# A change to a kernel

A Trainium2 kernel in Tile. Each change is traced through the code before it is run; then its result is given, and at the end why.

## The inputs

From the reference program:

~~~python
D_MODEL = 1024
BATCH = 1
SEQ = 1024
DEPTH = 2
MIX_WIDTH = D_MODEL
GM_GROUPS = 4
GM_CH = MIX_WIDTH // 2 // GM_GROUPS
GM_CHUNK = 128
GM_WIDTH = GM_GROUPS * GM_CH
ATT_HEADS = 8
ATT_HD = MIX_WIDTH // 2 // ATT_HEADS
ATT_WIDTH = ATT_HEADS * ATT_HD
DILATED_PATTERNS = ((128, 1), (512, 4), (2048, 16))
ATT_BLOCK = 128
DIL_PAD = ATT_BLOCK * 16
IN_EVEN = 2 * GM_WIDTH + 3 * ATT_WIDTH + MIX_WIDTH
RW_HEAD = 64
RW_HEADS = D_MODEL // RW_HEAD
RW_DECAY_LORA = 64
RW_AAA_LORA = 64
RMS_EPS = 1e-6
LNX_EPS = 64e-5
N_EVEN = (DEPTH + 1) // 2
N_ODD = DEPTH // 2
kernel_name = "hybrid_gmlp_dilated_alibi_rwkv7"
_first_inputs = setup_inputs
~~~

The reference program's inputs, by name, type and shape:

~~~text
x: float32 [1, 1024, 1024]
ln_even: float32 [1, 1024]
w_in_even: float32 [1, 1024, 3584]
gm_norm: float32 [1, 4, 128]
gm_ws: float32 [1, 4, 128, 128]
gm_b: float32 [1, 4, 128]
w_out_even: float32 [1, 1024, 1024]
ln_odd: float32 [1, 1024]
rw_mu: float32 [1, 6, 1024]
rw_wr: float32 [1, 1024, 1024]
rw_wk: float32 [1, 1024, 1024]
rw_wv: float32 [1, 1024, 1024]
rw_wg: float32 [1, 1024, 1024]
rw_w0: float32 [1, 1024]
rw_w1: float32 [1, 1024, 64]
rw_w2: float32 [1, 64, 1024]
rw_a0: float32 [1, 1024]
rw_a1: float32 [1, 1024, 64]
rw_a2: float32 [1, 64, 1024]
rw_kk: float32 [1, 1024]
rw_ka: float32 [1, 1024]
rw_rk: float32 [1, 16, 64]
rw_lnw: float32 [1, 1024]
rw_lnb: float32 [1, 1024]
rw_wo: float32 [1, 1024, 1024]
final_norm: float32 [1024]
~~~

## The kernel

This version passes the check below. Parts that the changes do not touch are left out, as marked.

~~~python
import math
from contextlib import ExitStack
import concourse.bass as bass
import concourse.tile as tile
from concourse import mybir
from concourse._compat import with_exitstack
F32 = mybir.dt.float32
F32R = mybir.dt.float32r
I32 = mybir.dt.int32
AF = mybir.ActivationFunctionType
OP = mybir.AluOpType
AX = mybir.AxisListType
S = 1024
D = 1024
P = 128
KT = D // P
NB = S // P
CB = 256
GW = 512
HD = 64
NHD = 16
NC = 16
CH = 64
EPS = 1e-6
BIG = 1e30
C0 = math.exp(-0.5)
MAN = {mybir.EngineType.PE, mybir.EngineType.DVE, mybir.EngineType.Activation}
ENG = {mybir.EngineType.PE, mybir.EngineType.DVE, mybir.EngineType.Activation, mybir.EngineType.Pool}
N4 = 34
LQ = 3
SQ = 5
GELU0 = math.sqrt(2.0 / math.pi)
GELU1 = 0.044715 * GELU0
NY = 4
NA = 6
NT = 4
XD = 6
GR = 9
FT = ((("BK", 3), ("BK", 3), ("BK", 3)), (("Nt", 1), ("tm", 1), ("FX", 1)), (("UV", 3), ("UV", 3), ("UV", 3)))
N2 = 7
# ... lines 41 to 50 stand in the diff
SCAN_END = (
    "Lr1 S0 Fl0 U0 ib2 g1 Fm0 Lr5 Lr2 st0 Y0 keep1 mY0 mY1 g1 W1 ib3 Lr6 uv1 Lr7 Ls5 U1 ic0 Ls2 gx1 lX0 Ls7 st1 "
    "Sb0 Y1 Ls1 Ls6 Fv0 W2 keep2 Fl1 mx0 g4 ma0 g2 mb0 Yd0 Lr0 g2 Pl1 U2 Fm1 Fy0 st2 Fv1 Lr4 Lr3 Fy1 Y2 W3 Ls0 "
    "Ft0 Ls3 U3 Fs0 Y3 R3 Ft1 Pl0 Ls4 Fl2 Fl3 Fm2 Pl7 Fm3 Fv2 Pl3 Fs1 p5 p3 Fy2 Fv3 p4 Fy3 p2 p5 p27 Fl4 S1 Ft2 "
    "Pl4 p2 Pl2 Fl5 Fs2 Pl6 p6 Fm4 Yd1 p5 Fm5 Fv4 Fy4 Ft3 p11 p16 Fs3 Fv5 Fy5 p3 p2 Pn1 Ft4 Pn0 Fs4 p4 p21 Fl7 "
    "Fl6 Fm6 Fm7 Pl5 Fv6 Ft5 p12 p2 Fs5 Fy6 Fv7 p30 Fy7 Po1 Pn2 Pn4 p13 Po2 Ft6 Fs6 Pn3 p14 Ft7 Po0 Po4 p13 Fs7 "
    "p3 p27 Pn5 Pn6 p26 Po6 Po5 Pn7 Po3 Po7")
def order(text):
    for tok in text.split():
        name = tok.rstrip("0123456789")
        yield name, int(tok[len(name):])
def bc(ap, n, p=P):
    return bass.AP(tensor=ap.tensor, offset=ap.offset, ap=[[0, p], [1, n]])
class Ctx:
    def s4(self, shape, dtype, name):
        return self.p4.tile(shape, dtype, name=name, tag="s4", bufs=N4)
    def s2(self, shape, dtype, name):
        return self.p2.tile(shape, dtype, name=name, tag="s2", bufs=N2)
    def bA(self, shape, name):
        return self.ps.tile(shape, F32, name=name, tag="bA", bufs=3)
    def bB(self, shape, name):
        return self.ps.tile(shape, F32, name=name, tag="bB", bufs=1)
    def bC(self, shape, name):
        return self.ps.tile(shape, F32, name=name, tag="bC", bufs=2)
    def bD(self, shape, name):
        return self.ps.tile(shape, F32, name=name, tag="bD", bufs=1)
def split(g, raw, shape, name, sub):
    nc = g.nc
    hi, lo = g.s4(shape, F32R, name + "h"), g.s4(shape, F32R, name + "l")
    nc.scalar.activation(hi, raw, AF.Copy)
    sub.tensor_tensor(lo, raw, hi.bitcast(F32), OP.subtract)
    return hi, lo
def load_half(g, w, c0, i):
    raw = g.s4([P, 4, CB], F32, "wraw")
    g.nc.sync.dma_start(raw, w[i * 512:(i + 1) * 512, c0:c0 + CB].rearrange("(k p) c -> p k c", p=P))
    return raw
def split_wk(g, raws, sub=None):
    return [split(g, raw, [P, 4, CB], "w", sub or (g.nc.vector if i else g.nc.gpsimd)) for i, raw in enumerate(raws)]
def wk(t):
    return (lambda k: t[k // 4][0][:, k % 4, :]), (lambda k: t[k // 4][1][:, k % 4, :])
def load_wk(g, w, c0, sub=None):
    return wk(split_wk(g, [load_half(g, w, c0, i) for i in range(2)], sub))
def load_m(g, w, c0, i):
    raw = g.s4([P, KT, P], F32, "wraw")
    g.nc.sync.dma_start(raw, w[:, c0 + i * P:c0 + (i + 1) * P].rearrange("(k p) c -> p k c", p=P))
    return raw
def split_wm(g, raws, sub=None):
    return [split(g, raw, [P, KT, P], "w", sub or (g.nc.vector if i else g.nc.gpsimd)) for i, raw in enumerate(raws)]
def wm(t):
    return (lambda k, m: t[m][0][:, k, :]), (lambda k, m: t[m][1][:, k, :])
def load_wm(g, w, c0):
    return wm(split_wm(g, [load_m(g, w, c0, i) for i in range(2)]))
def mm3(nc, ps, ah, al, bh, bl):
    n = 0
    for k in range(KT):
        for a, b in ((ah, bh), (ah, bl), (al, bh)):
            nc.tensor.matmul(ps, a(k), b(k), start=(n == 0), stop=(n == 3 * KT - 1))
            n += 1
def token_major(g, x, w, evac, fs=(0, 1)):
    tokens_major(g, x, ((w, evac),), fs)
def tokens_major(g, x, parts, fs=(0, 1), ahead=lambda b, i: None):
    ps = [None] * len(parts)
    for b in range(4 * fs[0], 4 * fs[-1] + 4):
        sl = slice((b % 4) * P, (b % 4 + 1) * P)
        for i, ((wh, wl), evac) in enumerate(parts):
            if b % 2 == 0:
                ps[i] = g.bA([P, 2, CB], "pj")
            ahead(b, i)
            mm3(g.nc, ps[i][:, b % 2, :], lambda k: x[0][k // 2, b // 4][:, k % 2, sl],
                lambda k: x[1][k // 2, b // 4][:, k % 2, sl], wh, wl)
            if b % 2:
                evac(b // 2, ps[i])
def chan_major(g, x, w, evac, fs=(0, 1)):
    wh, wl = w
    for f in fs:
        for m in range(2):
            ps = g.bA([P, 512], "pj")
            mm3(g.nc, ps, lambda k: wh(k, m), lambda k: wl(k, m),
                lambda k: x[0][k // 2, f][:, k % 2, 0:512], lambda k: x[1][k // 2, f][:, k % 2, 0:512])
            evac(m, f, ps)
def rstd(g, ss, scale, eps, n):
# ... lines 132 to 138 left out
    t = g.sm.tile([P, n], F32, name=f"rt{n}")
# ... lines 140 to 161 left out
def even_layer(g, a):
# ... lines 163 to 167 left out
    X = (hh, hl)
    lnb = g.s4([P, D], F32, "lnb")
    junk = g.s4([P, D], F32, "junk")
    xt = [g.s4([P, D], F32, "xt") for _ in range(NB)]
    def load_x(b0, b1):
# ... lines 173 to 179 left out
    def scale(b, n=1):
        for i in range(n):
            sl = slice(i * D // n, (i + 1) * D // n)
            nc.vector.scalar_tensor_tensor(xt[b][:, sl], xt[b][:, sl], rs[b], lnb[:, sl], op0=OP.mult, op1=OP.mult)
    def transposed(b, qs=(0, 1)):
        sl = slice((b % 4) * P, (b % 4 + 1) * P)
        for q in qs:
# ... lines 187 to 189 left out
            for i in range(2):
                h = hh[2 * q + i, b // 4][:, :, sl]
                src = pt[:, 2 * i:2 * i + 2, :]
                nc.scalar.activation(h, src, AF.Copy)
                nc.vector.tensor_tensor(hl[2 * q + i, b // 4][:, :, sl], src, h.bitcast(F32), OP.subtract)
# ... lines 195 to 206 left out
    def ev_qk(c, dram, scale):
        def fn(m, f, ps):
            th = g.s2([P, 512], F32R, "th")
            tl = g.s2([P, 512], F32R, "tl")
            nc.scalar.activation(th, ps, AF.Copy, scale=scale)
            nc.vector.scalar_tensor_tensor(tl, ps, scale, th.bitcast(F32), op0=OP.mult, op1=OP.subtract)
            sl = slice(f * 512, (f + 1) * 512)
            nc.sync.dma_start(dram[2 * c + m][:, 0, sl], th.bitcast(F32))
            nc.sync.dma_start(dram[2 * c + m][:, 1, sl], tl.bitcast(F32))
        return fn
    st = {}
    def ev_va(c):
        st["va"] = [g.s4([P, 4, CB], F32, "va") for _ in range(2)]
        def fn(b2, ps):
            v = st["va"][b2 // 2][:, 2 * (b2 % 2):2 * (b2 % 2) + 2, :]
            gelu2(v, ps, 2)
        return fn
    def spatial(c):
        va = st["va"]
        ss = g.sm.tile([P, NB, 2], F32, name="vss", bufs=1)
        junk = g.s2([P, P], F32, "junk")
# ... lines 228 to 237 left out
        st["sp"] = [g.s4([P, S], F32, "sp") for _ in range(2)]
        for i in range(2):
            gi = 2 * c + i
            for f in range(2):
                ps = g.bA([P, 4, P], "pj")
# ... lines 243 to 246 left out
    def gelu2(o, ps, n):
        t = g.s2([P, 512], F32, "gl").rearrange("p (a b) -> p a b", a=n) if n > 1 else g.s2([P, 512], F32, "gl")
# ... lines 249 to 252 left out
        nc.vector.scalar_tensor_tensor(o, t, 1.0, ps, op0=OP.add, op1=OP.mult)
    def silu2(o, ps):
        nc.scalar.activation(o, ps, AF.Tanh, scale=0.5)
        nc.vector.scalar_tensor_tensor(o, o, 1.0, ps, op0=OP.add, op1=OP.mult)
    def ev_u(c):
        def fn(m, f, ps):
            t = g.s2([P, 512], F32, "ug")
            gelu2(t, ps, 1)
            s = st["sp"][m][:, f * 512:(f + 1) * 512]
            nc.gpsimd.tensor_tensor(s, s, t, OP.mult)
        return fn
    def ev_z(c):
# ... lines 265 to 267 left out
        def fn(m, f, ps):
            if c >= 2:
                silu2(st["z", 2 * c + m - 4][:, f * 512:(f + 1) * 512], ps)
                return
            z = g.s2([P, 512], F32, "zg")
            silu2(z, ps)
            s = st["sp"][m][:, f * 512:(f + 1) * 512]
            (nc.vector if m else nc.gpsimd).tensor_tensor(s, s, z, OP.mult)
            nc.sync.dma_start(g.y_d[f][2 * c + m], s)
        return fn
    def gate(p, ob):
# ... lines 279 to 282 left out
    def W_va(c): return load_wk(g, W, 512 + c * CB)
    def W_q(c): return load_wm(g, W, 1024 + c * CB)
    def W_k(c): return load_wm(g, W, 1536 + c * CB)
    def W_u(c): return load_wm(g, W, c * CB)
    def W_z(c): return load_wm(g, W, 2560 + c * CB)
    plan = list(order(EVEN_PLAN))
    chunks = [t for t in plan if t[0] not in ("h", "s", "c")]
    loader = dict(va=W_va, q=W_q, k=W_k, u=W_u, z=W_z)
# ... lines 291 to 304 left out
    load_x(0, 1)
    nc.sync.dma_start(lnb, bc(a["ln_even"], D))
    wr = [[load_half(g, W, 2048, i) for i in range(2)]]
    load_x(1, 2)
    wr.append([load_half(g, W, 2048 + CB, i) for i in range(2)])
    load_x(2, NB)
# ... lines 311 to 339 left out
    at = None
    obs = {}
    i = 0
    for kind, c in plan:
# ... lines 344 to 355 left out
        for p in list(obs):
            if ("z", p) in st:
                gate(p, obs.pop(p))
    at.close()
def gmlp_consts(g, a):
    nc = g.nc
    g.gmn = g.s2([P, GW], F32, "gmn")
    nc.sync.dma_start(g.gmn, bc(a["gm_norm"], GW))
    g.gmb = g.s2([P, 4, P], F32, "gmb")
    nc.sync.dma_start(g.gmb.rearrange("p g t -> p (g t)"), bc(a["gm_b"], GW))
    ws = g.s2([P, 4, P], F32, "ws")
# ... lines 367 to 370 left out
    g.wsT = g.s2([P, 4, P], F32, "wsT")
    pt = g.bA([P, 4, P], "pj")
# ... lines 373 to 391 left out
        ve.tensor_scalar(cnt, dist, float(P), None, op0=OP.is_le)
# ... lines 393 to 409 left out
class Attention:
# ... lines 411 to 416 left out
    def head(self, h):
# ... lines 418 to 421 left out
        rh, rl = slice(r0, r0 + HD), slice(HD - r0, P - r0)
# ... lines 423 to 441 left out
        for qq in range(S // QW):
            nj = 2 * qq + 2
            ng = (nj + 3) // 4
            pth = [pool.tile([P, 4, QW], F32R, name="pth", bufs=2) for _ in range(ng)]
            ptl = [pool.tile([P, 4, QW], F32R, name="ptl", bufs=2) for _ in range(ng)]
# ... lines 447 to 488 left out
        for f in range(2):
# ... lines 490 to 493 left out
            sl = slice(f * 512, (f + 1) * 512)
            nc.vector.tensor_tensor(ob[:, sl], ob[:, sl], rb.rearrange("p j t -> p (j t)"), OP.mult)
        return ob
def even_out(g, a, hT):
# ... lines 498 to 500 left out
    with tc.tile_pool(name="e3", bufs=2, reuse_waits="tile") as pool:
        ws = [load_wk(g, W, c * CB) for c in range(D // CB)]
# ... lines 503 to 506 left out
        for b in range(NB):
# ... lines 508 to 515 left out
            for c2 in range(2):
                ps = g.bA([P, 2, CB], "pj")
                for i in range(2):
                    wh, wl = ws[2 * c2 + i]
                    mm3(nc, ps[:, i, :], lambda k: yh[:, k], lambda k: yl[:, k], wh, wl)
                cs = slice(c2 * 512, (c2 + 1) * 512)
# ... lines 522 to 535 left out
def odd_params(g, a):
# ... lines 537 to 543 left out
    pp = g.bA([P, 512], "pj")
# ... lines 545 to 560 left out
    g.smask = g.s2([P, 8, CH], F32, "smask")
    nc.vector.memset(g.smask, 1.0)
    nc.vector.memset(g.smask[:, :, 0:1], 0.0)
def lora_weights(g, a):
# ... lines 565 to 572 left out
    return [split(g, t, [P, KT, P], "la", nc.vector) for t in (raw, wm)]
def lora(g, hT, wt, TH, UA):
    nc = g.nc
    for f in range(2):
        ps = g.bA([P, 512], "pj")
        n = 0
        for kk in range(4):
# ... lines 580 to 584 left out
            for i in range(2):
                for (wh, wl), o in ((wt[0], 1), (wt[1], 0)):
                    for x, y in ((wh, hh), (wh, hl), (wl, hh)):
                        nc.tensor.matmul(ps, x[:, 2 * kk + i, :], y[:, i, o:o + 512], start=(n == 0), stop=(n == 47))
                        n += 1
        sl = slice(f * 512, (f + 1) * 512)
        th = g.s2([64, 512], F32, "lth")
        nc.scalar.activation(th, ps[0:64], AF.Tanh)
        nc.scalar.activation(TH[0:64, sl], th, AF.Copy)
        nc.vector.tensor_tensor(TH[64:128, sl], th, TH[0:64, sl].bitcast(F32), OP.subtract)
        nc.scalar.activation(UA[64:128, sl], ps[64:128], AF.Copy)
        nc.vector.tensor_tensor(UA[0:64, sl], ps[64:128], UA[64:128, sl].bitcast(F32), OP.subtract)
def mixed(g, hT, i, fs, x):
    nc = g.nc
    xh, xl = x
    for f in fs:
        for kk in range(4):
            h = g.s4([P, 2, 512], F32R, "xh")
            l = g.s4([P, 2, 512], F32R, "xl")
            for j in range(2):
                k = 2 * kk + j
                t = g.s2([P, 512], F32, "xm")
# ... lines 607 to 612 left out
                nc.scalar.activation(h[:, j], t, AF.Copy)
                (nc.vector if j or not i else nc.gpsimd).tensor_tensor(l[:, j], t, h[:, j].bitcast(F32), OP.subtract)
            xh[kk, f], xl[kk, f] = h, l
def mixed_out(g, hT, i, f, dst):
    nc = g.nc
    for k in range(KT):
        src = hT[k // 2, f][:, k % 2]
        t, h, l = g.s2([P, 512], F32, "xm"), g.s2([P, 512], F32R, "xh"), g.s2([P, 512], F32R, "xl")
        nc.scalar.activation(t, src[:, 1:513], AF.Copy, scale=g.onemu[:, i, k:k + 1])
        nc.vector.scalar_tensor_tensor(t, src[:, 0:512], g.pr[:, i, k:k + 1], t, op0=OP.mult, op1=OP.add)
        nc.scalar.activation(h, t, AF.Copy)
        (nc.vector if k % 2 else nc.gpsimd).tensor_tensor(l, t, h.bitcast(F32), OP.subtract)
        for j, p in enumerate((h, l)):
            nc.sync.dma_start(dst[j][k // 2][:, k % 2], p.bitcast(F32))
class Prep:
    def __init__(self, g, a, pool):
        self.g, self.a, self.pool = g, a, pool
        self.TH = pool.tile([P, S], F32R, name="TH")
        self.UA = pool.tile([P, S], F32R, name="UA")
        self.w2 = {}
    def second(self, p):
        if p not in self.w2:
            g, nc = self.g, self.g.nc
            self.w2 = {p: []}
            for n in ("rw_w2", "rw_a2"):
                raw = self.pool.tile([P, P], F32, name="w2", bufs=1)
                for i in range(2):
                    nc.sync.dma_start(raw[64 * i:64 * i + 64], self.a[n][0][:, p * P:(p + 1) * P])
                hi = self.pool.tile([P, P], F32R, name=n + "h", bufs=2)
                lo = self.pool.tile([P, P], F32R, name=n + "l", bufs=2)
                nc.scalar.activation(hi, raw, AF.Copy)
                nc.vector.tensor_tensor(lo, raw, hi.bitcast(F32), OP.subtract)
                self.w2[p].append((hi, lo))
        return self.w2[p]
    def __call__(self, p, f, pk):
        g, nc, pool = self.g, self.g.nc, self.pool
        sl = slice(f * 512, (f + 1) * 512)
        kk, rk = g.pr[:, 8, p:p + 1], g.pr[:, 10, p:p + 1]
        c3 = lambda t: t.rearrange("p (c t) -> p c t", t=CH)
        ks = pool.tile([P, 512], F32, name="ks", bufs=2)
        nc.scalar.activation(ks, pk, AF.Copy)
        rt = pool.tile([P, 512], F32, name="rl", bufs=2)
        nc.sync.dma_start(rt, g.r_d[p][:, sl])
        pz = g.bB([P, 2, 512], "pz")
        tz = pool.tile([P, 2, 512], F32, name="tz", bufs=2)
        for i, ((wh, wl), src, b) in enumerate(zip(self.second(p), (self.TH, self.UA), (g.w0h, g.a0h))):
            nc.tensor.matmul(pz[:, i], wh, src[:, sl], start=True, stop=False)
            nc.tensor.matmul(pz[:, i], wl, src[:, sl], start=False, stop=True)
            nc.scalar.activation(tz[:, i], pz[:, i], AF.Tanh, bias=b[:, p:p + 1], scale=0.5)
        tw, ta = tz[:, 0], tz[:, 1]
        nc.vector.tensor_scalar(tw, tw, 0.5, 0.5, op0=OP.mult, op1=OP.add)
        L = pool.tile([P, 512], F32, name="L", bufs=2)
        E = tw
        nc.vector.tensor_tensor_scan(L, g.smask.rearrange("p c t -> p (c t)"), tw, 0.0, op0=OP.mult, op1=OP.add)
        nc.scalar.activation(E, L, AF.Exp, scale=-C0)
        nc.scalar.activation(L, L, AF.Exp, scale=C0)
        E3, En = c3(E), c3(L)
        nc.gpsimd.tensor_copy(g.EC[:, p, f * 8:(f + 1) * 8, None], E3[:, :, CH - 1:CH])
        AR = pool.tile([P, 8, 2, CH], F32, name="AR", bufs=2)
        BK = pool.tile([P, 8, 2, CH], F32, name="BK", bufs=2)
        nc.vector.scalar_tensor_tensor(AR[:, :, 0, 1:CH], c3(ks)[:, :, 1:CH], kk, E3[:, :, 0:CH - 1],
                                       op0=OP.mult, op1=OP.mult)
        nc.vector.tensor_scalar(AR[:, :, 0, 0:1], c3(ks)[:, :, 0:1], kk, None, op0=OP.mult)
        (nc.vector if p % 2 else nc.gpsimd).tensor_tensor(AR[:, :, 1, :], c3(rt), E3, OP.mult)
        nc.vector.scalar_tensor_tensor(BK[:, :, 0, :], c3(ta), 1.0, c3(ks), op0=OP.add, op1=OP.mult)
        nc.vector.scalar_tensor_tensor(BK[:, :, 0, :], BK[:, :, 0, :], g.kkn[:, p:p + 1], En, op0=OP.mult, op1=OP.mult)
        nc.vector.tensor_scalar(ta, ta, g.kah[:, p:p + 1], g.kam[:, p:p + 1], op0=OP.mult, op1=OP.add)
        nc.gpsimd.tensor_tensor(ta, ta, ks, OP.mult)
        nc.vector.tensor_tensor(BK[:, :, 1, :], c3(ta), En, OP.mult)
        sq = ks
        nc.scalar.activation(sq, ks, AF.Square, scale=kk)
        nc.vector.scalar_tensor_tensor(ta, rt, rk, ta, op0=OP.mult, op1=OP.mult)
        pss = g.bC([64, 512], "pt")
        nc.tensor.matmul(pss[0:32], g.sel, sq, start=True, stop=True)
        nc.tensor.matmul(pss[32:64], g.sel, ta, start=True, stop=True)
        so = pool.tile([64, 512], F32, name="so", bufs=1)
        nc.vector.tensor_copy(so, pss)
        nc.sync.dma_start(g.ss_d[:, p, sl], so[0:2])
        nc.sync.dma_start(g.bo_d[:, p, sl], so[32:34])
        nc.sync.dma_start(g.A_d[:, f * 8:(f + 1) * 8, p], AR)
# ... lines 693 to 698 stand in the diff
    pool = st.enter_context(tc.tile_pool(name="prep", bufs=1, reuse_waits="tile"))
    prep = Prep(g, a, pool)
    def store(dst, ps, func):
        t = g.s2([P, 512], F32, "rt")
        nc.scalar.activation(t, ps, func)
        nc.sync.dma_start(dst, t)
    def ev_r(c):
        return lambda m, f, ps: store(g.r_d[2 * c + m][:, f * 512:(f + 1) * 512], ps, AF.Copy)
    def ev_k(c):
# ... lines 708 to 714 stand in the diff
                nc.sync.dma_start(g.v_d[(2 * b2 + j) * P:(2 * b2 + j + 1) * P, :, c * P:(c + 1) * P], t[:, j])
        return fn
    plan = []
    for i, n, fn, ld, ev in ((0, "rw_wr", chan_major, load_wm, ev_r), (2, "rw_wk", chan_major, load_wm, ev_k),
                             (3, "rw_wv", token_major, load_wk, ev_v)):
        for c in range(D // CB):
            plan.append((i, a[n][0], fn, ld, ev, c))
    w = load_wm(g, plan[0][1], 0)
    xn = ({}, {})
    mixed(g, hT, 0, (0,), xn)
    lora(g, hT, wt, prep.TH, prep.UA)
    mixed(g, hT, 0, (1,), xn)
    for j, (i, W, fn, ld, ev, c) in enumerate(plan):
        if c == 0:
            x, xn = xn, ({}, {})
        if j + 1 < len(plan):
            nxt = plan[j + 1][3](g, plan[j + 1][1], plan[j + 1][5] * CB)
        else:
            gate = Gate(g, a["rw_wg"][0], xn)
            gate.load(0)
            gate.load(1)
            gate.split(0)
            gate.split(1)
        if j == 9:
            norms(g)
        if j == XD:
            mixed_out(g, hT, 5, 1, g.xg_d)
        if c == 3:
# ... lines 743 to 751 stand in the diff
    st.close()
    g.p2s.close()
    late = st.enter_context(tc.tile_pool(name="scan", bufs=1, reuse_waits="tile"))
    gate.pool = late
    g.s2 = lambda shape, dtype, name: late.tile(shape, dtype, name=name, bufs=1)
    rw = Rwkv(g, late)
    for c in range(2):
        rw.load(c)
    o = Out(g, a, out, late)
    with tc.manual_schedule(engines=ENG | {mybir.EngineType.SP}):
        rw.start(gate)
        for b in range(NB - 2):
            rw.step(b, gate)
    with tc.manual_schedule(engines=ENG | {mybir.EngineType.SP}):
        rw.end(gate, o)
    st.close()
class Gate:
    def __init__(self, g, W, x):
        self.g, self.W, self.x = g, W, x
        self.raw, self.w, self.pool = {}, {}, None
        self.rest = self.pieces()
    def load(self, n):
        g = self.g
        if n < GR:
            raw = g.s4([P, KT, P], F32, "wraw")
        else:
            raw = self.pool.tile([P, KT, P], F32, name="wraw", bufs=1)
        self.raw[n] = raw
        g.nc.sync.dma_start(raw, self.W[:, (n % KT) * P:(n % KT + 1) * P].rearrange("(k p) c -> p k c", p=P))
    def split(self, n):
        nc = self.g.nc
        self.w[n] = split(self.g, self.raw.pop(n), [P, KT, P], "w", nc.vector if n < 2 or n >= KT else nc.gpsimd)
    def load_x(self, kk):
        for j in range(2):
            self.x[j][kk, 1] = t = self.x[j][kk, 0]
            self.g.nc.sync.dma_start(t.bitcast(F32), self.g.xg_d[j][kk])
    def mm(self, n, ps, k):
        nc, f = self.g.nc, n // KT
        (wh, wl), xh, xl = self.w[n], self.x[0][k // 2, f], self.x[1][k // 2, f]
        for i, (u, v) in enumerate(((wh, xh), (wh, xl), (wl, xh))):
            nc.tensor.matmul(ps, u[:, k], v[:, k % 2], start=(k == 0 and i == 0), stop=(k == KT - 1 and i == 2))
    def finish(self, n, ps):
        g, f = self.g, n // KT
        del self.w[n]
        t = g.s2([P, 512], F32, "XT")
        g.nc.scalar.activation(t, ps, AF.Silu)
        g.nc.scalar.dma_start(g.sg_d[n % KT, :, f * 512:(f + 1) * 512], t)
    def pieces(self):
        for n in range(2 * KT):
            ps = self.g.bA([P, 512], "pj")
            for k in range(KT):
                self.mm(n, ps, k)
                if k == KT - 1:
                    self.finish(n, ps)
                yield
def norms(g):
    nc = g.nc
    g.rn = rn = g.consts.tile([P, NB, 32], F32, name="rn")
    for c2 in range(2):
        for e in range(2):
            for b in range(2):
                l0 = ((2 * e + b) * 2 + c2) * 8
                src = bass.AP(tensor=g.ss_d.tensor, offset=g.ss_d.offset + e * KT * S + c2 * 64 + 32 * b,
                              ap=[[S, 8], [128, NB], [1, 32]])
                nc.sync.dma_start(rn[l0:l0 + 8], src)
    nc.vector.tensor_scalar(rn[0:64], rn[0:64], 1e-24, None, op0=OP.max)
    nc.vector.reciprocal(rn[0:64], rn[0:64])
    nc.vector.tensor_copy(rn[64:128], rn[0:64])
class Rwkv:
    def __init__(self, g, pool):
        nc = g.nc
        self.g, self.pool = g, pool
        self.T = {}
        self.rings = {}
        X = self.ring("X", 0, 1, [P, 2, KT, CH])
        for e in range(2):
            nc.gpsimd.memset(X[32 + 64 * e:64 + 64 * e, :, :, 0:32], 0.0)
        self.Ws = pool.tile([P, KT, CH], F32, name="Ws")
    def ring(self, name, c, n, shape):
        k = name, c % n
# ... lines 832 to 834 left out
    def load(self, c):
# ... lines 836 to 840 left out
        self.T[c] = dict(A=A, BK=BK)
# ... lines 842 to 849 left out
    def scores(self, c, qq):
# ... lines 851 to 855 left out
        for i in range(4):
            q = 4 * qq + i
            for j in range(2):
                for e in range(2):
                    r, o = slice(64 * e, 64 * e + 64), slice(64 * (e ^ j), 64 * (e ^ j) + 64)
                    nc.tensor.matmul(pm[o, e, i], BK[r, q, e ^ j], A[r, q, 1], start=True, stop=True)
        nc.scalar.activation(t["MY"].rearrange("p (e q) t -> p e q t", e=2)[:, :, 4 * qq:4 * qq + 4], pm, AF.Copy)
    def alphas(self, c):
# ... lines 864 to 867 left out
        for q in range(KT):
            for e in range(2):
                r = slice(64 * e, 64 * e + 64)
                nc.tensor.matmul(pa[r, q], t["A"][r, q, 0], t["BK"][r, q, e], start=True, stop=True)
            for e in range(2):
                r, o = slice(64 * e, 64 * e + 64), slice(64 - 64 * e, 128 - 64 * e)
# ... lines 874 to 897 left out
    def mask_AK(self, c):
        nc, t = self.g.nc, self.T[c]
        for r in (slice(0, 64), slice(64, 128)):
            nc.gpsimd.affine_select(t["AK"][r], t["AK"][r], pattern=[[0, KT], [1, CH]], compare_op=OP.is_ge, fill=0.0,
                                    base=-1, channel_multiplier=-1)
    def mask_MY(self, c):
        nc, t = self.g.nc, self.T[c]
        for r in (slice(0, 64), slice(64, 128)):
# ... lines 906 to 927 left out
    def inverse_a(self, b2):
# ... lines 929 to 931 left out
        X = Xf[:, 0:512].rearrange("p (c t) -> p c t", t=32)
# ... lines 933 to 945 left out
    def inverse_d(self, b2):
# ... lines 947 to 950 left out
        for par in range(2):
            h = slice(64 * par, 64 * par + 64)
# ... lines 953 to 955 left out
    def inverse_b(self, b2, i):
        g, nc = self.g, self.g.nc
        Nt, X, _, D = self.T[2 * b2]["inv"][:4]
# ... lines 959 to 961 left out
        for r0 in range(0, 8, step):
# ... lines 963 to 968 left out
            yield
# ... lines 970 to 973 left out
        yield
# ... lines 975 to 985 left out
    def merge_x(self, b2):
        nc, X = self.g.nc, self.ring("X", b2, 1, None)
        self.T[2 * b2]["mg"] = mg = self.pool.tile([P, 2, KT, 32], F32, name="rt", bufs=2)
        nc.vector.transpose(mg.rearrange("p c q t -> p (c q) t"), X.rearrange("p c q t -> p (c q) t")[:, :, 0:32])
    def merge_a(self, b2):
        g, nc = self.g, self.g.nc
        X, M = self.ring("X", b2, 1, None), self.ring("M", b2, 2, None)
        pt = g.bC([P, 2, KT, 32], "pt")
        self.T[2 * b2]["mh"] = mh = self.pool.tile([P, 2, KT, 32], F32, name="rt", bufs=2)
        for c in range(2):
            for q in range(KT):
                for e in range(2):
                    r, o = slice(64 * e + 32, 64 * e + 64), slice(64 * e, 64 * e + 32)
                    nc.tensor.matmul(pt[o, c, q], M[r, c, q, 0:32], X[r, c, q, 32:64], start=True, stop=True)
        for e in range(2):
            o = slice(64 * e, 64 * e + 32)
            nc.scalar.activation(mh[o], pt[o], AF.Copy)
    def merge_b(self, b2):
# ... lines 1004 to 1006 left out
        for c in range(2):
            for q in range(KT):
                for e in range(2):
                    o = slice(64 * e, 64 * e + 32)
                    nc.tensor.matmul(pt[o, c, q], mg[o, c, q], mh[o, c, q], start=True, stop=True)
        for e in range(2):
            o = slice(64 * e, 64 * e + 32)
            nc.scalar.activation(X[o, :, :, 32:64], pt[o], AF.Copy)
    def Wkeys(self, c):
        g, nc, t = self.g, self.g.nc, self.T[c]
        self.pw = pw = g.bA([P, KT, CH], "ch")
        for q in range(KT):
            for e in range(2):
                o, r = slice(64 * e, 64 * e + 64), slice(64 - 64 * e, 128 - 64 * e)
                nc.tensor.matmul(pw[o, q], t["AK"][r, q], t["UV"][r, e, q], start=q == 0, stop=False)
            yield
    def W(self, c):
        g, nc, t = self.g, self.g.nc, self.T[c]
        rest = self.Ystate(c - 1) if c else iter(())
        for q in range(KT):
            for e in range(2):
                o = slice(64 * e, 64 * e + 64)
                nc.tensor.matmul(self.pw[o, q], t["A"][o, q, 0], t["S"][o, q],
                                 start=False, stop=q == KT - 1)
            next(rest, None)
        nc.scalar.activation(self.Ws, self.pw, AF.Copy)
        next(rest, None)
    def U(self, c):
        g, nc, t = self.g, self.g.nc, self.T[c]
        X = self.ring("X", c // 2, 1, None)
        pu = g.bA([P, KT, CH], "ch")
        rest = self.Wkeys(c + 1) if c < NC - 1 else iter(())
        for q in range(KT):
            for e in range(2):
                o = slice(64 * e, 64 * e + 64)
                nc.tensor.matmul(pu[o, q], X[o, c % 2, q], self.Ws[o, q], start=True, stop=True)
            next(rest, None)
        for e in range(2):
            o = slice(64 * e, 64 * e + 64)
            nc.scalar.activation(t["UV"][o, e], pu[o], AF.Copy)
    def new_S(self, c):
        S = self.pool.tile([P, KT, CH], F32, name="S", bufs=3)
        self.T[c]["S"] = S
        return S
    def keep(self, c):
        g = self.g
        if c < NC - 1:
            S = self.new_S(c + 1)
            g.nc.gpsimd.tensor_tensor(S, self.T[c]["S"], g.EC[:, :, c:c + 1].to_broadcast([P, KT, CH]), OP.mult)
    def state(self, c):
        g, nc, t = self.g, self.g.nc, self.T[c]
        if c < NC - 1:
            pd = g.bA([P, KT, CH], "ch")
            for q in range(KT):
                for e in range(2):
                    r = slice(64 * e, 64 * e + 64)
                    nc.tensor.matmul(pd[r, q], t["BKT"][:, q, r], t["UV"][:, e, q], start=True, stop=True)
            S = self.T[c + 1]["S"]
            nc.vector.tensor_tensor(S, pd, S, OP.add)
    def Yout(self, c):
        g, nc, t = self.g, self.g.nc, self.T[c]
        self.py = g.bD([P, KT, CH], "py")
        for q in range(KT):
            for e in range(2):
                nc.tensor.matmul(self.py[64 - 64 * e:128 - 64 * e, q], t["MY"][:, 8 * e + q], t["UV"][:, e, q],
                                 start=q == 0, stop=False)
    def Ystate(self, c):
        g, nc, t = self.g, self.g.nc, self.T[c]
        py, Y = self.py, self.Y
        for q in range(KT):
            for e in range(2):
                r, o = slice(64 * e, 64 * e + 64), slice(64 - 64 * e, 128 - 64 * e)
                nc.tensor.matmul(py[o, q], t["A"][r, q, 1], t["S"][r, q], start=False, stop=q == KT - 1)
            if q < KT - 1:
                yield
        yield
        nc.scalar.activation(Y[:, c % 2], py, AF.Copy)
    def store_Y(self, b):
        for e in range(2):
            self.g.nc.sync.dma_start(self.g.Y_d[b].rearrange("(c t) h d -> t c h d", c=2)[:, :, 8 * e:8 * e + 8],
                                     self.Y[64 - 64 * e:128 - 64 * e])
    def start(self, gate):
        g, nc = self.g, self.g.nc
# ... lines 1090 to 1096 stand in the diff
                   ic=self.inverse_c, lX=self.load_X, mx=self.merge_x, ma=self.merge_a, mb=self.merge_b,
                   dec=self.decayed, T=self.transposed, mA=self.mask_AK, mY=self.mask_MY,
                   uv=self.load_uv, V=lambda i: list(self.Wkeys(i)), W=self.W, keep=self.keep, zs=zs)
        for name, i in order(SCAN_START):
            ops[name](i)
    def ops(self, b, gate):
        c = 2 * b
        return dict(
            U=lambda i: self.U(c + i), st=lambda i: self.state(c + i), keep=lambda i: self.keep(c + i),
            W=lambda i: self.W(c + i), sc=lambda i: self.scores(c + 4 + i // 2, i % 2),
            al=lambda i: self.alphas(c + 4 + i), sM=lambda i: self.store_M(b + 2 + i),
            lM=lambda i: self.load_M(b + 2 + i), ip=lambda i: self.inverse_p(b + 2 + i),
            ia=lambda i: self.inverse_a(b + 2 + i),
            ie=lambda i: self.inverse_d(b + 2 + i), ib=lambda i: [next(self.rows, None) for _ in range(i)],
            ic=lambda i: self.inverse_c(b + 1 + i), lX=lambda i: self.load_X(b + 1 + i),
            mx=lambda i: self.merge_x(b + 1 + i), ma=lambda i: self.merge_a(b + 1 + i),
            mb=lambda i: self.merge_b(b + 1 + i), dec=lambda i: self.decayed(c + 4 + i),
            T=lambda i: self.transposed(c + 4 + i), Y=lambda i: self.Yout(c + i),
            mA=lambda i: self.mask_AK(c + 4 + i), mY=lambda i: self.mask_MY(c + 2 + i), R=lambda i: list(self.Ystate(c + i)),
            uv=lambda i: self.load_uv(c + 2 + i), ld=lambda i: c + i < NC and self.load(c + i),
            g=lambda i: [next(gate.rest, None) for _ in range(i)],
            gl=lambda i: b + KT + i < 2 * KT and gate.load(b + KT + i),
            gx=lambda i: b + KT + i < 2 * KT and gate.split(b + KT + i),
            Yd=lambda i: self.store_Y(b + i))
    def new_Y(self):
        self.Y = self.pool.tile([P, 2, KT, CH], F32, name="Y", bufs=1)
    def step(self, b, gate):
        self.new_Y()
        ops = self.ops(b, gate)
        for name, i in order(SCAN_STEP):
            ops[name](i)
    def end(self, gate, o):
        g = self.g
        ops = self.ops(NB - 2, gate)
        def store_Y(i):
            self.store_Y(NB - 2 + i)
            if i == 0:
                self.new_Y()
        self.new_Y()
        ops.update(Yd=store_Y, S=lambda i: o.setup_norm() if i else o.setup(), Sb=lambda i: o.bonus(), Lr=o.load, Ls=o.split, Fl=o.operands, Fm=o.centre, Fv=o.variance, Fy=o.scaled,
                   Ft=o.gated, Fs=o.parts, Pl=o.residual, p=o.project, Pn=o.norm, Po=o.store)
        for name, i in order(SCAN_END):
            ops[name](i)
class Out:
    def __init__(self, g, a, out, pool):
        self.g, self.a, self.out, self.pool = g, a, out, pool
        self.raw, self.w, self.T = {}, {}, {}
        self.rest = self.pieces()
    def setup(self):
        g, a, nc = self.g, self.a, self.g.nc
        self.lnw = g.s4([P, D], F32, "lnw")
        nc.sync.dma_start(self.lnw, bc(a["rw_lnw"], D))
        self.bor = g.s4([NHD, S], F32, "bor")
        nc.sync.dma_start(self.bor, g.bo_d.rearrange("e q s -> (e q) s"))
    def setup_norm(self):
        g = self.g
        self.fn = g.s4([P, D], F32, "fn")
        fn = self.a["final_norm"]
        g.nc.sync.dma_start(self.fn, bass.AP(tensor=fn.tensor, offset=fn.offset, ap=[[0, P], [1, D]]))
        self.junk = g.s4([P, D], F32, "junk")
    def bonus(self):
        g, nc = self.g, self.g.nc
        self.bon = g.sm.tile([P, NB, NHD], F32, name="bon", bufs=1)
        pt = g.bC([P, NB, NHD], "pt")
        for b in range(NB):
            nc.tensor.transpose(pt[:, b], self.bor[:, b * P:(b + 1) * P], g.ident[0:NHD, 0:NHD])
        nc.scalar.activation(self.bon, pt, AF.Copy)
    def load(self, j):
        g, c, i = self.g, j // 2, j % 2
        self.raw[j] = raw = g.s4([P, 4, CB], F32, "wraw")
        src = self.a["rw_wo"][0][i * 512:(i + 1) * 512, c * CB:(c + 1) * CB]
        g.nc.sync.dma_start(raw, src.rearrange("(k p) c -> p k c", p=P))
    def split(self, j):
        nc = self.g.nc
        self.w[j] = split(self.g, self.raw.pop(j), [P, 4, CB], "w", nc.vector if j % 3 == 0 else nc.gpsimd)
    def operands(self, b):
        g, nc = self.g, self.g.nc
        t = self.T.setdefault(b, {})
        Y, vt, t["sq"] = [self.pool.tile([P, 1056 if k == "Nt" else 1024], F32, name=k, bufs=n)[:, 0:1024]
                          .rearrange("p (h d) -> p h d", d=CH) for k, n in FT[b % len(FT)]]
# ... lines 1177 to 1215 left out
    def parts(self, b):
        t = self.T[b]
        t["yh"], t["yl"] = split(self.g, t["sg"], [P, KT, P], "y", self.g.nc.gpsimd)
# ... lines 1219 to 1221 left out
    def pieces(self):
        g, nc = self.g, self.g.nc
        for b in range(NB):
            t = self.T.setdefault(b, {})
            for c2 in range(2):
                ps = g.bA([P, 2, CB], "pj")
                for i in range(2):
                    for k in range(KT):
                        wh, wl = self.w[(2 * c2 + i) * 2 + k // 4]
                        for j, (u, v) in enumerate(((t["yh"], wh), (t["yh"], wl), (t["yl"], wh))):
# ... lines 1232 to 1236 left out
                        yield
    def project(self, n):
        for _ in range(n):
            next(self.rest)
    def norm(self, b):
# ... lines 1242 to 1246 left out
        nc.vector.scalar_tensor_tensor(x1, x1, rs, self.fn, op0=OP.mult, op1=OP.mult)
# ... lines 1248 to 1250 left out
def build(ctx, tc, a, out):
# ... lines 1252 to 1261 left out
    g.ps = pool(name="ps", space=bass.MemoryType.PSUM)
    dram = pool(name="dram", space=bass.MemoryType.DRAM)
    jp = g.s2([P, P], I32, "jp")
# ... lines 1265 to 1278 left out
    g.xg_d = [[dram.tile([P, 2, 512], F32, name=f"xg{j}_{kk}") for kk in range(4)] for j in range(2)]
# ... lines 1280 to 1306 left out
~~~

## The check

Each version is built for the chip and then run in the instruction-level simulator with its race detector on. The run must end, and the outputs must be finite and agree with the reference within bounds. A version can fail by a data race, a semaphore race, a deadlock, NaN or inf, wrong values, a read of memory that it has not written, or a refusal by the build. The simulator fills memory that was never written with NaN and refuses most reads of bytes that still belong to an earlier tile. Tile gives a tile its slot at its first write; tiles of one tag take their slots in the order in which the code first writes them, while other ready work may be reordered; a deadlock over slots is found when the kernel is built. The race detector takes semaphore waits and drains, with what follows from them, as order. Queue order serves between TensorE's matmuls and transposes, except in the row-tile case below; on another engine it does not order a compute instruction's write after an earlier compute instruction's read, whatever the distance. It also counts as data races, when nothing orders them, two engines on one PSUM bank and 32-partition quadrant, reads included; two matmuls from different row tiles of one tiling mode into one bank and quadrant; and two Pool instructions in which different Q7 cores both read or both write the same 16 partitions, the cores being counted from each operand's start partition. A wait on an engine's compute instruction covers its earlier compute instructions. Most reads of SBUF or PSUM bytes last written under another tensor's name are refused, padding included.

## Change 1, to the kernel above

~~~diff
--- before.py
+++ after.py
@@ -41,10 +41,10 @@
 EVEN_PLAN = (
     "q0 k0 h0 z2 h1 q1 h2 k1 h3 va0 s0 h4 u0 h5 z3 h6 z0 h7 va1 s1 u1 z1")
 SCAN_START = (
-    "g4 L2 g4 L4 L3 g7 al0 al1 sM0 ip0 wx2 g2 sc0 L7 g2 sc1 dec0 L9 uv0 ld2 g3 wx3 sc2 g2 wx4 sc3 dec1 g2 lM0 T0 "
-    "ld3 L6 g4 mA0 mY0 ia0 L5 g2 al2 wx5 g2 sc4 T1 ld4 g3 al3 sM1 ie0 sc5 dec2 g3 wx6 ib8 sc6 g2 sc7 dec3 uv1 T2 "
-    "zs0 g3 ic0 g4 wx7 mA1 mY1 ip1 lM1 lX0 keep0 g4 T3 g5 L8 mx0 xl0 V0 uv2 ma0 g2 wx8 xl1 ia1 mA2 g2 xl2 mb0 ie1 "
-    "W0 ld5 mA3 g2 xl3 ib3")
+    "vp3 al0 vp1 al1 sM0 ip0 vp2 lM0 vp2 ia0 ie0 g4 L2 sc0 g4 L4 L3 sc1 dec0 ib8 ld2 g7 wx2 g2 sc2 L7 g2 sc3 dec1 "
+    "L9 uv0 T0 ld3 g3 wx3 ic0 ip1 lX0 g2 wx4 T1 al2 mA0 mY0 g2 L6 ld4 g4 sc4 L5 g2 wx5 mx0 al3 sM1 ma0 sc5 dec2 "
+    "g2 mb0 T2 g3 lM1 sc6 g3 wx6 sc7 dec3 ia1 mA1 mY1 uv1 g2 zs0 g3 ie1 T3 g4 wx7 keep0 g4 mA2 g5 L8 xl0 V0 uv2 "
+    "g2 wx8 xl1 g2 xl2 W0 ld5 mA3 g2 xl3 ib3")
 SCAN_STEP = (
     "U0 al0 ib2 st0 al1 Y0 uv1 keep1 mA0 mA1 W1 sM0 sc0 ib3 ld6 U1 sc1 g1 mY0 mY1 ic0 st1 dec0 lM0 Y1 g1 W2 keep2 "
     "ip0 lX0 gx1 uv2 sc2 Yd0 T0 g1 sc3 ia0 ld7 mx0 ma0 dec1 ie0 g2 mb0 g2 T1 g2 ib3 gl2")
@@ -693,6 +693,22 @@
         nc.sync.dma_start(g.BK_d[0:64, f * 8:(f + 1) * 8, p], BK[0:64])
         for j in range(2):
             nc.sync.dma_start(g.BK_d[64:128, f * 8:(f + 1) * 8, p, 1 - j], BK[64:128, :, j])
+def last_values(g, x, w, evac):
+    wh, wl = w
+    for b in range(4, 8):
+        sl = slice((b % 4) * P, (b % 4 + 1) * P)
+        if b % 2 == 0:
+            ps = g.bA([P, 2, CB], "pj")
+        n = 0
+        for k in range(KT):
+            for i, v in ((0, wh), (0, wl), (1, wh)):
+                g.nc.tensor.matmul(ps[:, b % 2, :], x[i][k // 2, 1][:, k % 2, sl], v(k), start=(n == 0), stop=(n == 3 * KT - 1))
+                n += 1
+            if k == 3:
+                yield
+        if b % 2:
+            evac(b // 2, ps)
+        yield
 def odd_layer(g, a, hT, wt, out):
     nc, tc = g.nc, g.tc
     st = ExitStack()
@@ -708,7 +724,7 @@
         return lambda m, f, ps: prep(2 * c + m, f, ps)
     def ev_v(c):
         def fn(b2, ps):
-            t = g.s2([P, 2, 2, CB // 2], F32, "rt")
+            t = g.s2([P, 512], F32, "XT").rearrange("p (j e c) -> p j e c", j=2, e=2)
             for j in range(2):
                 nc.scalar.activation(t[:, j].rearrange("p e (q d) -> p e q d", d=CH),
                                      ps[:, j].rearrange("p (q e d) -> p e q d", e=2, d=CH), AF.Copy)
@@ -743,9 +759,11 @@
             ni = plan[j + 1][0] if j + 1 < len(plan) else 5
             fn(g, x, w, ev(c), (0,))
             mixed(g, hT, ni, (0,), xn)
-            fn(g, x, w, ev(c), (1,))
             if ni != 5:
+                fn(g, x, w, ev(c), (1,))
                 mixed(g, hT, ni, (1,), xn)
+            else:
+                gate.last = last_values(g, x, w, ev(c))
         else:
             fn(g, x, w, ev(c))
         w = nxt
@@ -1090,7 +1108,7 @@
         def zs(i):
             nc.gpsimd.memset(self.new_S(0), 0.0)
         self.pm = g.bB([P, 2, 2, 4, CH], "pm")
-        ops = dict(L=gate.load, wx=gate.split, xl=gate.load_x, ld=self.load,
+        ops = dict(vp=lambda i: [next(gate.last, None) for _ in range(i)], L=gate.load, wx=gate.split, xl=gate.load_x, ld=self.load,
                    g=lambda i: [next(gate.rest, None) for _ in range(i)],
                    sc=lambda i: self.scores(i // 2, i % 2), al=self.alphas, sM=self.store_M, lM=self.load_M,
                    ip=self.inverse_p, ia=self.inverse_a, ie=self.inverse_d, ib=lambda i: [next(self.rows, None) for _ in range(i)],
~~~

### Trace

1. The hunks, in order.
- `SCAN_START`: adds `vp3 vp1 vp2 vp2` at the head, pulls `al0 al1 sM0 ip0 lM0 ia0 ie0` ahead of the first `g`, and reorders the rest. It touches tags `bA` (3 slots), `bC`, `s4` (34 slots) and the rings.
- `last_values`: a new generator for blocks 4 to 7 of the last `rw_wv` column chunk. It reads `x[i][k // 2, 1]` and `w`, writes a `bA` tile `[P, 2, CB]` and calls `evac`.
- `ev_v`: the staging tile becomes `g.s2([P, 512], F32, "XT")`, viewed as j=2, e=2.
- Plan loop: for `ni == 5` the half f=1 is deferred into `gate.last`.
- `start`: adds the op `vp`.

2. Does `last_values` compute what `token_major(..., (1,))` did? The old range was `range(4 * fs[0], 4 * fs[-1] + 4)`, which is 4..7, with the same `sl`. The pairs `(0, wh), (0, wl), (1, wh)` match `mm3`. n runs 0..23, with start at 0 and stop at `3 * KT - 1` = 23. Each half is 256 fp32, so the tile is 2 KiB, one bank. The Trainium skill, page "PSUM — Partial Sum Buffer", states that a starting matmul clears the bank's written-bits and not its data. Block 5 starts after block 4 has stopped, so half 0 survives until `evac(2, ps)`.

3. Is the generator drained? Each block yields at `k == 3` and at its end. That makes 8 yields, and 3+1+2+2 = 8 calls.
- `vp3`: block 4 k0..3, block 4 k4..7, block 5 k0..3.
- `vp1`: block 5 k4..7 and `evac(2)`.
- `vp2`: block 6.
- `vp2`: block 7 and `evac(3)`, which stands before the eighth yield.
All `v_d` rows 512..1023 of column chunk 3 get written. In `fn(g, x, w, ev(c), ...)` terms, `x`, `w` and `ev(3)` are bound as arguments at creation, before `w = nxt`.

4. Slots of `bA`. The first `pj` is open across `al0`, and the second across `lM0`. The allocation of `pa` in `alphas` is left out. If it is `bA`, the order is pj, pa0, pa1, pj. At most two are unfinished at once, and the fourth takes a slot that one of the first three has released. No gate tile is open before `g4`. Three slots suffice.

5. Which pool does the staging tile use? For j=8..11 (f=0) `g.s2` is still the class method, with tag `s2`, so the name is irrelevant and 2048 bytes is the size as before. The deferred calls run after `g.s2 = lambda shape, dtype, name: late.tile(shape, dtype, name=name, bufs=1)`, so they do not touch the closed `p2` pool. They share the one `XT` slot with `Gate.finish`, which has the same shape `[P, 512]` F32. No space is added, and the name avoids `rt`, which `merge_x` allocates with `bufs=2`. The order of use is evac(2), evac(3), then finish(0) at gate piece 8. Each is an ACT write followed by stores that Tile must wait on before the slot is reused. The stores of `ev_v` issue on `nc.sync` right after the write, and nothing between them waits on a later `XT`.

6. SP queue cycle? Under `manual_schedule` the SP order is: `v_d` stores of evac(2), `sM0`, `lM0`, `v_d` stores of evac(3), `L2`. The evac(3) ACT write waits on the evac(2) stores, which were issued earlier. The `v_d` stores wait on PE work whose operands `x` and `w` were made before the scan. The loads `rw.load(0)` and `rw.load(1)` precede the block. Every wait points backwards in trace order.

7. Do the `s4` tiles `x[.][kk, 1]` and `w` stay alive long enough, and does that block a slot? They are released by their last reader, now the eighth `vp` call. No `s4` allocation is printed before `L2`, which follows all `vp`. The live set at the end of the plan is:
- V operands: 16 tiles, of which the 8 for f=0 are freed after the f=0 pass.
- `w`: 4 tiles.
- Gate weights 0 and 1: 4 tiles, plus 2 raws that are freed at split.
- `xn` for f=0: 8 tiles.
All of these are allocated before the old f=1 call, at the same trace position as now; with the 8 f=0 operands freed and the 8 `hT` tiles counted, they come to 32 of the 34 slots, so none of them needed an f=1 release. `hT` is no longer read after `mixed(g, hT, 5, (0,), xn)`. From `L2` on, the deferred tiles are free.

8. Gate token counts. The old `g` sum is 4+4+7+2+2+3+2+2+4+2+2+3+3+2+3+4+4+5+2+2+2 = 64. The new sum is 4,4,7,2,2,3,2,2,4,2,2,3,3,2,3,4,4,5,2,2,2, the same sequence, 64. Weight n is first needed at piece 8n+1. The running totals at each split are:
- `wx2` at 15, needed at 17.
- `wx3` at 22, needed at 25.
- `wx4` at 24.
- `wx5` at 32.
- `wx6` at 40.
- `wx7` at 49.
- `wx8` at 60.
Each `L` precedes its `wx`. `xl0` overwrites `x[j][0, 0]` at 58: n=7 covers pieces 57..64, and k=0,1 are pieces 57 and 58, so both are done. `xl1` comes at 60, `xl2` at 62 and `xl3` at 64, each just after its last f=0 use.

9. Chains per token.
- b2=0: `al0 al1 sM0 ip0 lM0 ia0 ie0 ib8 ic0 lX0 mx0 ma0 mb0`, the old order.
- b2=1: `al2 al3 sM1`, `lM1 ia1 ie1 ib3`.
- `sc(2c) sc(2c+1) dec c T c` holds for c=0..3.
- `ld2` precedes `al2` and `ld3` precedes `al3`.
- `ld4` follows `T0`, `ld5` follows `W0`, and `V0` follows `mA0` and `uv0`.
- `uv0`, `uv1` and `uv2` read `v_d` rows of chunks 0..2, written in the f=0 pass.

10. Moved relations that need the omitted bodies.
- `ip1` now precedes `al2 al3 sM1`, where it used to follow them. For b2=0 and in `SCAN_STEP`, `ip0` follows `sM0`. It still follows `ic0`, and it has no visible tie to `lM` (it comes before `lM` in `SCAN_START` and after it in `SCAN_STEP`). `self.T[2]` exists since `ld2`. That fits a preparation of buffers, but `inverse_p` is left out.
- `uv0` precedes `T0`, and `dec0` precedes `ld2`; both follow from the old order or are harmless on the printed lines.
- `T1` now precedes `mA0`, and `al2` precedes `mA0`, as in the old order for `al1`. `mA1` follows `al2` and `al3` in both orders.
- `uv1` still follows `T1` and `dec3`.
- `lM1` follows `mb0`. The `M` ring has 2 slots, and `al2 al3` write the other one, so `ma0` reads slot 0 untouched.

11. PSUM neighbours on PE. The `vp` matmuls use all 128 rows and are interleaved with the 64-row matmuls of `alphas`. They write different live tiles, and so different banks. ACT reads `ps` only after block 5 or block 7 stops, under Tile's dependency on that tile.

12. Weighing. The printed lines show no certain fault. The riskiest new access is the deferred evacuation after `g.p2s.close()`. It is closed by the rebinding of `g.s2` to `late` and by the shared `XT` name. The residual risks, in order, are the early `ip1` (stale or unwritten data), a slot deadlock in omitted allocations, and SBUF reuse of the closed pools by `late`. The forecast is a pass.

Verdict before the run: it passes the check (chance of passing: 66 in 100).

### Result

The version failed with a data race.

~~~text
PsumBankConflict: PSUM bank conflict (core 0): PE WRITE(ch_10140) and the earlier PE WRITE(ch_10140) both use PSUM bank 3, partitions 0-31, and nothing orders them: the earlier instruction is PE instruction #5762 and engine PE is only synchronized with PE instructions through #5717. PSUM collision: two Tensor Engine matmuls from different row tiles (stationary operands at SBUF partitions 64 and 0, tiling mode 64x64) write the same PSUM bank quadrant (partitions 0-63 and 0-63) without ordering. The PE array runs different row tiles of one tiling mode concurrently; on trn2 this is NRT error 1004 (PSUM_COLLISION) at 4 or more fp32 columns per matmul and silently wrong sums at 1-2 columns.
Prior Instruction I-10155 :  PE Matmult out=[dt.float32@ch_10140_set+448:[[512, 64], [1, 64]]] in=[dt.float32@UV_9633_set+65984:[[1024, 64], [1, 64]], dt.float32@AK_9269_set+65984:[[1024, 64], [1, 64]]] start_tensor_calc=False stop_tensor_calc=False tile_size=(64, 64) tile_position=(64, 0) 
Current Instruction I-10180 :  PE Matmult out=[dt.float32@ch_10140_set:[[512, 64], [1, 64]]] in=[dt.float32@S_10045_set:[[512, 64], [1, 64]], dt.float32@A_9220_set:[[1024, 64], [1, 64]]] start_tensor_calc=False stop_tensor_calc=False tile_size=(64, 64) tile_position=(0, 0) 
~~~

## Trying a fix

The message names two PE writes to `ch_10140`, bank 3, partitions 0-31. The prior one, `I-10155`, is #5762: it reads `AK` and `UV` at tile position (64, 0) and writes at +448, which is q=7, e=0 of `Wkeys(0)`. The current one, `I-10180`, reads `A` and `S` at (0, 0): q=0, e=0 of `W(0)`. PE is synchronized only through #5717. Formerly `ma0` and `mb0` followed `V0`: the `mb0` matmuls wait for ACT's `mh`, which waits for the `ma0` matmuls, hence for `V0`. The new `SCAN_START` puts both before `V0`; only `uv2 g2 wx8 xl1 g2 xl2` remain before `W0`. A repair can supply a PE wait that covers `V0`. Putting `V0` before `ma0` does so and leaves the inverse chain in place. `SCAN_STEP` and `SCAN_END` are unchanged.

~~~diff
--- before.py
+++ after.py
@@ -43,6 +43,6 @@
 SCAN_START = (
     "vp3 al0 vp1 al1 sM0 ip0 vp2 lM0 vp2 ia0 ie0 g4 L2 sc0 g4 L4 L3 sc1 dec0 ib8 ld2 g7 wx2 g2 sc2 L7 g2 sc3 dec1 "
-    "L9 uv0 T0 ld3 g3 wx3 ic0 ip1 lX0 g2 wx4 T1 al2 mA0 mY0 g2 L6 ld4 g4 sc4 L5 g2 wx5 mx0 al3 sM1 ma0 sc5 dec2 "
-    "g2 mb0 T2 g3 lM1 sc6 g3 wx6 sc7 dec3 ia1 mA1 mY1 uv1 g2 zs0 g3 ie1 T3 g4 wx7 keep0 g4 mA2 g5 L8 xl0 V0 uv2 "
+    "L9 uv0 T0 ld3 g3 wx3 ic0 ip1 lX0 g2 wx4 T1 al2 mA0 mY0 g2 L6 ld4 g4 sc4 L5 g2 wx5 mx0 al3 sM1 V0 ma0 sc5 dec2 "
+    "g2 mb0 T2 g3 lM1 sc6 g3 wx6 sc7 dec3 ia1 mA1 mY1 uv1 g2 zs0 g3 ie1 T3 g4 wx7 keep0 g4 mA2 g5 L8 xl0 uv2 "
     "g2 wx8 xl1 g2 xl2 W0 ld5 mA3 g2 xl3 ib3")
 SCAN_STEP = (
~~~

`uv0` and `mA0` already stand before the new place of `V0`, and the `ma0`, ACT, `mb0` chain then orders it before `W0`. The new cost is one `bA` slot held for longer, beside an open gate tile, which leaves one of three. `SCAN_STEP` already holds a `ch` and a gate tile while `pd` comes and goes. Left-out allocations in `ia1`, `ie1` or `T2`, and a fault later in the scan, remain the risks; a pass is likely. Chance of passing: 80 in 100.

The patched version passed the check.

The run confirms that `V0` before `ma0`, the only move, cures the race: the `mb0` matmuls now wait behind `V0`, and no further wait is added. The patched version was not run on a chip. The rest of the reordering and the deferred values stay. Given up is one `bA` slot from gate piece 32 to 58; from 58 to 62 change 1 held it already. How left-out lines use `bA` was forecast unseen. The order still depends on token placement.

## Why change 1 failed

The Trainium skill, page "PSUM — Partial Sum Buffer": different row tiles must not write one bank and quadrant at the same time, and software must synchronise them. The check does not take queue order as that synchronisation. Before the change the wait through `mh` protected these unchanged lines.

On a chip (not run), message and page agree that overlap gives error 1004. Page "TensorE: Matmul & The Clock Gate" of the skill has matmuls start and end in order, so 12 full-array matmuls between make overlap doubtful. Neither settles it.

The trace in hindsight. No step visited the pair `V0`, `W0`. Step 11, "PSUM neighbours on PE", tested only the new `vp` matmuls and closed on "different live tiles". It assumed that row-tile conflicts could come only from added code. Step 9 checked only that "`V0` follows `mA0` and `uv0`", and judged `mx0 ma0 mb0` to be "the old order" within its own chain, missing that `ma0` and `mb0` had crossed `V0`.

The printed code showed it, so step 12's "The printed lines show no certain fault" was false: `Wkeys` takes its operands from the half opposite to its output, while `W` takes them from the same half.

The counts in steps 3 and 8 recount correctly (8 yields, 64 pieces). Two accesses that step 12 singled out, the early `ip1` (ranked first among its residual risks) and the deferred evacuation (which it held to be closed), are unchanged in the patched version, which passed.

To carry over. When a hand-written schedule is reordered, find each PSUM tile whose bank and quadrant are written from two row tiles of one tiling mode, list what stands between the two groups in the old and new order, and confirm that before the second group TensorE still has an explicit drain, or a wait on the first group's last matmul or on something ordered after it.
